# A change to a kernel

A Trainium2 kernel in Tile. Each change is traced through the code before it is run; then its result is given, and at the end why.

## The inputs

From the reference program:

~~~python
D_MODEL = 1024
BATCH = 1
SEQ = 512
DEPTH = 2
N_MIXERS = 2
N_GLA_LAYERS = (DEPTH + 1) // 2
N_SB_LAYERS = DEPTH // 2
D_FF = 2816
EPS = 1e-6
GLA_HEADS = 4
GLA_DK = D_MODEL // 2
GLA_DV = D_MODEL
GLA_HK = GLA_DK // GLA_HEADS
GLA_HV = GLA_DV // GLA_HEADS
GLA_GATE_RANK = 16
GLA_GATE_TAU = 16.0
GLA_CHUNK = 64
GLA_IN_COLS = GLA_DK + GLA_DK + GLA_DV + GLA_DV + GLA_GATE_RANK
SB_HEADS = 16
SB_HD = D_MODEL // SB_HEADS
SB_QBLOCK = 128
SB_IN_COLS = 3 * D_MODEL
kernel_name = "hybrid_gla_stickbreaking_macaron"
_drawn_inputs = setup_inputs
def setup_inputs(seed: int = 0) -> dict:
    key = jax.random.key(seed)
    ks = jax.random.split(key, 24)
    f32 = jnp.float32
    def nrm(k, shape, fan_in, gain=1.0):
        return jax.random.normal(k, shape, f32) * (gain * fan_in ** -0.5)
    def gain(k, shape):
        return 1.0 + 0.02 * jax.random.normal(k, shape, f32)
    return {
        "x": jax.random.normal(ks[0], (BATCH, SEQ, D_MODEL), f32),
        "ffn1_norm": gain(ks[1], (DEPTH, D_MODEL)),
        "ffn1_w_gate": nrm(ks[2], (DEPTH, D_MODEL, D_FF), D_MODEL),
        "ffn1_w_up": nrm(ks[3], (DEPTH, D_MODEL, D_FF), D_MODEL),
        "ffn1_w_down": nrm(ks[4], (DEPTH, D_FF, D_MODEL), D_FF),
        "mix_norm": gain(ks[5], (DEPTH, D_MODEL)),
        "ffn2_norm": gain(ks[6], (DEPTH, D_MODEL)),
        "ffn2_w_gate": nrm(ks[7], (DEPTH, D_MODEL, D_FF), D_MODEL),
        "ffn2_w_up": nrm(ks[8], (DEPTH, D_MODEL, D_FF), D_MODEL),
        "ffn2_w_down": nrm(ks[9], (DEPTH, D_FF, D_MODEL), D_FF),
        "gla_w_in": nrm(ks[10], (N_GLA_LAYERS, D_MODEL, GLA_IN_COLS), D_MODEL),
        "gla_w_gk2": nrm(ks[11], (N_GLA_LAYERS, GLA_GATE_RANK, GLA_DK), GLA_GATE_RANK),
        "gla_b_gk": 0.1 * jax.random.normal(ks[12], (N_GLA_LAYERS, GLA_DK), f32),
        "gla_o_norm": gain(ks[13], (N_GLA_LAYERS, GLA_HV)),
        "gla_w_out": nrm(ks[14], (N_GLA_LAYERS, GLA_DV, D_MODEL), GLA_DV),
        "sb_w_in": nrm(ks[15], (N_SB_LAYERS, D_MODEL, SB_IN_COLS), D_MODEL),
        "sb_w_out": nrm(ks[16], (N_SB_LAYERS, D_MODEL, D_MODEL), D_MODEL),
        "final_norm": gain(ks[17], (D_MODEL,)),
    }
def setup_inputs(seed=0):
    import zlib
    import numpy as np
    out = dict(_drawn_inputs(seed))
    spreads = {}
    factors = {'ffn1_norm': 3.835, 'ffn2_norm': 5.783, 'gla_o_norm': 15.75, 'final_norm': 8.246}
    for name, (base, spread) in spreads.items():
        noise = np.random.default_rng([zlib.crc32(name.encode()), seed]).standard_normal(out[name].shape)
        drawn = base * np.exp(spread * noise) if base else spread * noise
        out[name] = __import__('jax').numpy.asarray(drawn.astype(out[name].dtype))
    for name, factor in factors.items():
        out[name] = (out[name] * factor).astype(out[name].dtype)
    return out
~~~

## The kernel

This version passes the check below. Parts that the changes do not touch are left out, as marked.

~~~python
from contextlib import ExitStack
import numpy as np
import concourse.bass as bass
import concourse.tile as tile
from concourse import mybir
from concourse.masks import make_identity
from concourse._compat import with_exitstack
F32 = mybir.dt.float32
F32R = mybir.dt.float32r
BF16 = mybir.dt.bfloat16
U8 = mybir.dt.uint8
I32 = mybir.dt.int32
AF = mybir.ActivationFunctionType
ALU = mybir.AluOpType
PSUM = bass.MemoryType.PSUM
P = 128
T = 512
D = 1024
KD = D // P
# ... lines 20 to 26 left out
def decoder(ctx: ExitStack, tc: tile.TileContext, a: dict, out: bass.AP):
# ... lines 28 to 30 left out
    np_ = ctx.enter_context(tc.tile_pool(name="np", bufs=8))
    wp = ctx.enter_context(tc.tile_pool(name="wp", bufs=4))
    sp = ctx.enter_context(tc.tile_pool(name="sp", bufs=1))
    pp = ctx.enter_context(tc.tile_pool(name="pp", bufs=1, space=PSUM))
    banks = {"a": 2, "z": 3, "t": 2, "o": 1}
    order = "aazzztto"
    turn_ = [0]
    def psum(name, tag=None):
        if tag is None:
            tag = order[turn_[0] % 8]
            turn_[0] += 1
        return pp.tile([P, T], F32, tag=tag, bufs=banks[tag], name=name)
# ... lines 43 to 50 left out
    def two(m):
        return m.rearrange("p (h n) -> p n h", h=2)
    def four(m):
        return m.rearrange("p (h t n) -> p t n h", h=2, t=2)
    def pairs(ps):
        return ps.rearrange("p (n h) -> p n h", h=2)
    def quads(ps):
        return ps.rearrange("p (t n h) -> p t n h", t=2, h=2)
    def back_by(ps, u):
        return ps.rearrange("p (m u) -> p u m", u=u)
    def like(x, u):
        return x.rearrange("p (u m) -> p u m", u=u)
    def mm2(ps, l, r, first, last):
        mm(pairs(ps), l, two(r), first, last)
    def mm3(ps, wh, wl, mh, ml, first, last, o=pairs, m=two):
        ps, mh, ml = o(ps), m(mh), m(ml)
# ... lines 67 to 100 left out
    class Feed:
# ... lines 102 to 117 left out
        def step(self, n=1):
            while n > 0:
                if self.cur is None:
                    self.cur = self.start()
                if next(self.cur, self) is self:
                    self.cur = None
                else:
                    n -= 1
# ... lines 126 to 135 left out
    feed = Feed()
# ... lines 137 to 152 left out
    def tok(w, c0, evac, tag=None):
# ... lines 154 to 173 left out
    def back(w, r0, nf, hs, scale, nxt, late=0, tags=(None,) * 8):
# ... lines 175 to 249 left out
    def back_tok(w, r0, nf, hs, done):
# ... lines 251 to 256 left out
        def body(W):
            for i in range(NT):
                for dh in range(2):
                    ps = psum("ps_bt")
                    for f in range(nf):
                        wh, wl = W[dh * (nf // 2) + f // 2]
                        hh, hl = (quads(t)[:, i % 2, :, i // 2] for t in hs[f])
# ... lines 264 to 269 left out
    st = {}
# ... lines 271 to 278 left out
    def prep(k, gi):
        if k == 0:
            st["nh"], st["nl"] = [None] * KD, [None] * KD
        g = gT[:, gi * KD + k : gi * KD + k + 1]
        h = np_.tile([P, T], F32R, tag="xh", name="xh")
        l = np_.tile([P, T], F32R, tag="xl", name="xl")
        nc.scalar.activation(h, xs[k], AF.Copy, scale=g)
        nc.vector.scalar_tensor_tensor(
            out=l, in0=xs[k], scalar=g, in1=h.bitcast(F32), op0=ALU.mult, op1=ALU.subtract
# ... lines 288 to 290 left out
    def stats_a(tag=None):
        if st["ss"] is None:
            sums = st["sums"]
        else:
            ps = psum("ps_st", tag)
# ... lines 296 to 298 left out
        st["r4"] = rstd(sums, NT)
    def rstd(sums, n, more=None):
        v = sp.tile([P, n], F32, tag="rv", bufs=2, name="rv")
        nc.vector.tensor_scalar(
            out=v, in0=sums, scalar1=0.0 if more is None else more, scalar2=D * EPS, op0=ALU.add, op1=ALU.add
        )
        y = sp.tile([P, n], F32, tag="r4", bufs=2, name="r4")
        q = sp.tile([P, n], F32, tag="rq", bufs=2, name="rq")
        c = float(D) ** 0.5
        if n > 1:
# ... lines 309 to 311 left out
            nc.vector.tensor_scalar(
                out=y.bitcast(I32), in0=q.bitcast(I32), scalar1=-1.0, scalar2=float(0x5F3759DF), op0=ALU.mult, op1=ALU.add
            )
            for k in (1.0, 1.0, c):
                nc.vector.tensor_tensor(out=q, in0=y, in1=y, op=ALU.mult)
                nc.vector.scalar_tensor_tensor(out=q, in0=q, scalar=-0.5 * k, in1=v, op0=ALU.mult, op1=ALU.mult)
                nc.vector.scalar_tensor_tensor(out=y, in0=q, scalar=1.5 * k, in1=y, op0=ALU.add, op1=ALU.mult)
# ... lines 319 to 322 left out
        nc.vector.tensor_scalar(out=q, in0=q, scalar1=-0.5 * c, scalar2=1.5 * c, op0=ALU.mult, op1=ALU.add)
        r4 = sp.tile([P, n], F32, tag="r4", bufs=2, name="r4")
        nc.vector.tensor_tensor(out=r4, in0=y, in1=q, op=ALU.mult)
        return r4
    def stats_b(tag=None, turned=False):
        ps = psum("ps_R", tag)
        dgs = sp.tile([P, T], F32, tag="ss", name="dg")
        for i in range(NT):
            dg = dgs[:, i * P : (i + 1) * P]
            nc.vector.tensor_scalar(
                out=dg, in0=ident, scalar1=st["r4"][:, i : i + 1], scalar2=None, op0=ALU.mult
            )
            mm(ps[:, i * P : (i + 1) * P], ones, dg, True, True)
        st["R"] = sp.tile([P, T], F32, tag="sq", name="R")
        nc.vector.tensor_copy(st["R"], ps)
# ... lines 338 to 340 left out
    def two_halves(between=None, n=2):
        feed.finish()
        g = [feed.start() for _ in range(n)]
        for i in range(3):
            for x in g:
                next(x, None)
            if i == 0 and between is not None:
# ... lines 348 to 351 left out
        for evac, ps in deferred:
# ... lines 353 to 357 left out
    def act(o, i, fn, **kw):
        with tc.issue_after(st["tab"]):
            st["last"] = nc.scalar.activation(o, i, fn, **kw).ins
    class FFN:
# ... lines 362 to 364 left out
        def __init__(self, wg, wu, wd, gi, nxt, first=False, last=False):
            self.gi, self.normed, self.first = gi, False, first
            self.evac_g_, self.evac_u_ = self.evac_g, lambda ps: self.evac_u(ps, 0)
            if first:
                self.NORMED = 8
            self.defer, self.gates = [], []
            self.lead = []
            self.hs = [[] for _ in self.GROUPS]
# ... lines 373 to 375 left out
            for group, (c0, c1) in enumerate(self.GROUPS):
                slots, put = 2 * (c1 - c0), 0
                for i in range(slots):
                    c, f = c0 + i // 2, i % 2
                    if f == 0:
                        g, u = Chunk(cols(wg, c * 256, 256), KD, 256), Chunk(cols(wu, c * 256, 256), KD, 256)
                    d = self.defer if i == 0 and c == 0 else None
                    f_ = f
                    if first and c == 0:
                        g, u = (Chunk(cols(w, f * P, P), KD, P) for w in (wg, wu))
# ... lines 386 to 390 left out
                    elif c not in self.SEVEN_UP:
                        feat(g, f_, self.evac_g, defer=self.defer if first and i == 1 else d, o=quads, m=four)
                    elif f == 0:
                        feat(g, 0, self.evac_g, o=quads, m=four), feat(g, 1, self.evac_g, o=quads, m=four)
                    if c not in self.SEVEN_UP:
                        feat(u, f_, lambda ps, h=group: self.evac_u(ps, h), defer=d, o=quads, m=four)
# ... lines 397 to 407 left out
                n = 2 * (c1 - c0)
                end = group + 1 == len(self.GROUPS)
                downs = [(wd, c0 * 256, n, self.hs[group], part, nxt if end else None) for part in range(n)]
            self.count = len(feed.q) - base
            if last:
                back_tok(wd, c0 * 256, n, self.hs[group], nxt)
# ... lines 414 to 417 left out
        def seven(self, ch, group=None):
            H = T // 2
            s12, v = [None], {}
            def sums_12(t):
                s = s12[0] = self.tp.tile([P, KD, P], F32, tag="s", bufs=4, name="s12")
                nc.vector.tensor_tensor(out=s[:, 0:4], in0=t[:, 0:4, P:], in1=t[:, 4:8, P:], op=ALU.add)
                nc.vector.tensor_tensor(out=s[:, 4:8], in0=s[:, 0:4], in1=t[:, 0:4, 0:P], op=ALU.subtract)
                return s
            def sums_34(t):
                s = self.tp.tile([P, KD, P], F32, tag="s", bufs=4, name="s34")
                nc.vector.tensor_tensor(out=s[:, 0:4], in0=t[:, 0:4, 0:P], in1=t[:, 0:4, P:], op=ALU.subtract)
                nc.vector.tensor_tensor(out=s[:, 4:8], in0=t[:, 4:8, 0:P], in1=s12[0][:, 4:8], op=ALU.subtract)
                return s
            def prod(o, w, w0, b, first=True):
                for j in range(4):
                    bh, bl = b(j)
                    wh, wl = w[0][:, w0 + j], w[1][:, w0 + j]
                    for n, (l_, r_) in enumerate(((wh, bh), (wl, bh), (wh, bl))):
                        nc.tensor.matmul(
                            pairs(o), l_, r_, start=first and j + n == 0, stop=j == 3 and n == 2, skip_group_check=True
# ... lines 438 to 442 left out
            def add(o, x, y):
                nc.vector.tensor_tensor(out=o, in0=x, in1=y, op=ALU.add)
            def left(o, w):
                if group is None:
# ... lines 447 to 449 left out
            def rest(o, c):
                if group is None:
                    st["silu"] = nc.scalar.activation(o[:, c:T], o[:, c:T], AF.Silu).ins
                    self.gates.append(o)
# ... lines 454 to 456 left out
            def body_1(W):
                ax, s = W
                v["w"], v["z"], v["q"] = psum("ps_w"), psum("ps_z"), psum("ps_q")
# ... lines 460 to 463 left out
                nc.scalar.copy(v["u2"], w)
                yield
                prod(z, s, 4, lambda j: self.t_half(1, j))
                add(v["u2"], z, v["u2"])
                yield
                prod(q, s, 0, lambda j: self.t_half(0, j))
                v["c5"] = part("c5")
                nc.scalar.copy(v["c5"], q)
                yield
                prod(w, ax, 4, half(4, 0), first=False)
                left(v["o"], w)
                yield
            def body_2(W):
# ... lines 477 to 481 left out
                add(u3, y, v["u2"])
                nc.vector.tensor_tensor(out=o1[:, H:T], in0=u3, in1=v["c5"], op=ALU.add)
                yield
                prod(q, s, 4, half(4, 1), first=False)
                add(o0[:, H:T], q, v["u2"])
                rest(o0, H)
                yield
                o = v["w"][:, H:T]
                prod(o, a22, 0, lambda j: self.t_half(3, j))
                add(o1[:, 0:H], o, u3)
                rest(o1, 0)
                yield
            feed.q.append(Entry([(ch, lambda t: t[:, :, 0:P], KD, P), (ch, sums_12, KD, P)], body_1))
            feed.q.append(Entry([(ch, sums_34, KD, P), (ch, lambda t: t[:, 4:8, P:], 4, P)], body_2))
        def t_half(self, i, j):
            h, l = self.ts[2 * j + i // 2]
            c = slice(i % 2 * 256, i % 2 * 256 + 256)
            return two(h[:, c]), two(l[:, c])
        def scaled(self, k):
            t = self.tp.tile([P, T], F32, tag="t", name="xn")
            g = gT[:, self.gi * KD + k : self.gi * KD + k + 1]
            nc.vector.scalar_tensor_tensor(
                out=t, in0=xs[k], scalar=g, in1=st["R"], op0=ALU.mult, op1=ALU.mult
            )
            return t
        def cut(self, h, l, t):
            nc.scalar.copy(h, t)
            nc.vector.tensor_tensor(out=l, in0=t, in1=h.bitcast(F32), op=ALU.subtract)
            return h, l
        def normed_input(self):
            self.n, self.ts = [None] * KD, [None] * KD
            H = T // 2
            def sub(o, p, q):
                nc.vector.tensor_tensor(out=o, in0=p, in1=q, op=ALU.subtract)
            def piece(j):
                x, y = self.scaled(j), self.scaled(j + 4)
                for k, t in ((j, x), (j + 4, y)):
                    h = self.hp.tile([P, T], F32R, tag="nh", bufs=8, name="nh")
                    l = self.hp.tile([P, T], F32R, tag="nl", bufs=8, name="nl")
# ... lines 521 to 531 left out
        def sums(self):
# ... lines 533 to 536 left out
            return [lambda i=i: piece(i) for i in range(KD)]
        def evac_g(self, ps):
# ... lines 539 to 542 left out
            self.gates.append(t)
# ... lines 544 to 549 left out
        def close(self, t, group):
            h = self.hp.tile([P, T], F32R, tag="hh", name="hh")
            l = self.hp.tile([P, T], F32R, tag="hl", name="hl")
            self.hs[group].append(self.cut(h, l, t))
        def run(self, between=None):
            with tc.tile_pool(name="hp", bufs=8, reuse_waits="tile") as self.hp, tc.tile_pool(
                name="tp", bufs=5, reuse_waits="tile"
            ) as self.tp:
                st["few"] = self.hp
                new_norm()
                if self.first:
                    with tc.manual_schedule():
                        feed.entries(1)
                        stats_b(turned=True)
                        flush(self.defer)
                else:
                    two_halves(stats_a)
                    stats_b(turned=True)
                    flush(self.defer)
# ... lines 569 to 578 left out
                if between is not None:
# ... lines 580 to 584 left out
    class GLA:
        def __init__(self, w_in, w_gk2, b_gk, og, w_out, nxt):
            self.w_in, self.w_gk2, self.b_gk, self.og = w_in, w_gk2, b_gk, og
            self.defer = []
            self.q, self.k, self.b, self.v = [None] * 4, [None] * 4, [None] * 4, []
            self.gn, self.on, self.hs = [None] * KD, [None] * KD, []
            chunks = [Chunk(cols(w_in, c * 256, 256), KD, 256) for c in range(4)]
            def qk(h):
                feat(chunks[h // 2], h % 2, lambda ps: self.evac_q(h, ps), "a", self.defer if h < 2 else None)
            def kk(h):
                feat(chunks[2 + h // 2], h % 2, lambda ps: self.evac_k(h, ps), "a" if h else "z")
            qk(0), qk(1), kk(0), kk(1), qk(2), qk(3), kk(2), kk(3)
            for c in range(4):
                tok(w_in, 1024 + c * 256, lambda i, ps, c=c: self.evac_v(c, i, ps), "a")
                ch = Chunk(cols(w_in, 2048 + c * 256, 256), KD, 256)
                for f in range(2):
                    feat(ch, f, lambda ps, j=2 * c + f: self.evac_g(j, ps), "a")
            back(w_out, 0, KD, self.hs, 1.0, nxt, late=2, tags=("a", "a", "z", "z", "z", "t", "t", "o"))
        def page(self, name):
            return self.qp.tile([P, T], F32, tag="q", name=name)
        def evac_q(self, h, ps):
            self.q[h] = self.page("q")
            nc.vector.scalar_tensor_tensor(
                out=like(self.q[h], 2),
                in0=back_by(ps, 2),
                scalar=float(P) ** -0.5,
                in1=like(st["R"], 2),
# ... lines 612 to 614 left out
        def evac_k(self, h, ps):
            self.k[h] = self.page("k")
            nc.vector.tensor_tensor(
                out=like(self.k[h], 2), in0=back_by(ps, 2), in1=like(st["R"], 2), op=ALU.mult
            )
        def evac_v(self, c, i, ps):
            nc.scalar.activation(
                like(self.v[i][:, c * 256 : c * 256 + 256], 2),
                back_by(ps, 2),
                AF.Copy,
                scale=st["r4"][:, i : i + 1],
            )
        def evac_g(self, j, ps):
            self.gn[j] = self.gp.tile([P, T], F32, tag="g", name="gn")
            nc.vector.tensor_tensor(
                out=like(self.gn[j], 2), in0=back_by(ps, 2), in1=like(st["R"], 2), op=ALU.mult
# ... lines 631 to 633 left out
            nc.scalar.activation(t, g, AF.Abs)
            act(t, t, AF.Exp, scale=-1.0)
            act(t, t, AF.Ln, bias=1.0)
            nc.vector.scalar_tensor_tensor(out=t, in0=g, scalar=0.0, in1=t, op0=ALU.min, op1=ALU.subtract)
            act(t, t, AF.Exp)
            nc.vector.tensor_tensor(out=g, in0=g, in1=t, op=ALU.mult)
        def gate_weights(self):
            def fold(x, y):
                nc.vector.tensor_tensor(out=x, in0=x, in1=y, op=ALU.add)
            gr = self.ep.tile([P, KD, 16], F32, tag="e", name="gr")
# ... lines 644 to 646 left out
            for u in range(2):
# ... lines 648 to 650 left out
                nc.scalar.copy(gs[:, :, 0:16], r)
                nc.vector.tensor_tensor(
                    out=gs[:, :, 32:48], in0=r, in1=gs[:, :, 0:16].bitcast(F32), op=ALU.subtract
# ... lines 654 to 660 left out
            self.w2 = [self.gp.tile([P, T], F32R, tag="g", name="w2" + t) for t in "hl"]
            nc.scalar.copy(self.w2[0], w2)
            nc.vector.tensor_tensor(
                out=self.w2[1][0:64], in0=w2[0:64], in1=self.w2[0][0:64].bitcast(F32), op=ALU.subtract
# ... lines 665 to 676 left out
            nc.vector.tensor_tensor(out=ey[:, 0:64], in0=ident[:, 0:64], in1=ident[:, 64:P], op=ALU.add)
            self.eye = self.ep.tile([P, 32], F32, tag="eye", bufs=1, name="eye")
            nc.vector.tensor_tensor(out=self.eye, in0=ey[:, 0:32], in1=ey[:, 32:64], op=ALU.add)
# ... lines 680 to 682 left out
        def gate_low(self):
            self.psg = psum("ps_gk", "z")
            for k in range(KD):
                mm(self.psg, self.gs[k], st["h"][k], k == 0, False)
                mm(self.psg, self.gs[k], st["l"][k], False, k == KD - 1)
        def gate_logits(self):
            g, ga, (wh, wl) = self.gf, self.ga, self.w2
            nc.vector.tensor_tensor(out=g[0:48], in0=self.psg[0:48], in1=st["R"][0:48], op=ALU.mult)
            nc.scalar.copy(ga[0:48], g[0:48])
            nc.vector.tensor_tensor(out=ga[64:112], in0=g[0:48], in1=ga[0:48].bitcast(F32), op=ALU.subtract)
            self.la = []
            for i in range(NT):
                ps = psum("ps_z", "z")
                s = slice(i * P, (i + 1) * P)
# ... lines 697 to 699 left out
                nc.scalar.activation(t, ps, AF.Abs)
                act(t, t, AF.Exp, scale=-1.0)
                act(t, t, AF.Ln, bias=1.0)
                nc.vector.scalar_tensor_tensor(
                    out=t, in0=ps, scalar=0.0, in1=t, op0=ALU.min, op1=ALU.subtract
                )
                self.la.append(t)
        def decay(self, h):
            ps = psum("ps_d", "t")
# ... lines 709 to 712 left out
        def levels(self, h):
            q, k, b = self.q[h], self.k[h], self.b[h]
            S = self.S[h] = self.Ss[h % 2]
            def prepare(B):
                def halves(t):
                    r = t.rearrange("p (n two c) -> p n two c", two=2, c=B)
# ... lines 719 to 721 left out
                ref = b0[:, :, B - 1 : B].to_broadcast([P, T // (2 * B), B])
                nc.vector.tensor_tensor(out=e0, in0=ref, in1=b0, op=ALU.subtract)
                nc.vector.tensor_tensor(out=e1, in0=b1, in1=ref, op=ALU.subtract)
                act(e, e, AF.Exp)
# ... lines 726 to 728 left out
            es = []
            for B in LEVELS:
                es.append(prepare(B))
                yield
            yield
            coarse, fine = psum("ps_S", "z"), psum("ps_C", "z")
            def tile_(ps, c0, j, l, r):
                n = 1
                for d in r.shape[1:]:
                    n *= d
                o = ps[j * 32 : j * 32 + 32, c0 : c0 + n]
                if len(r.shape) == 3:
                    o = o.rearrange("p (m c) -> p m c", c=r.shape[2])
                nc.tensor.matmul(o, l, r, start=True, stop=True, skip_group_check=True)
            with tc.manual_schedule(engines={mybir.EngineType.PE}):
                for i in range(NT):
                    c = i * P
                    for j, (li, m, n) in enumerate(((0, 64, 64), (0, 64, 64), (1, 96, 32))):
                        tile_(coarse, (0, 0, T // 2)[j] + i * n, j, es[li][:, c + j * 32 : c + j * 32 + 32], es[li][:, c + m : c + m + n])
                    tile_(coarse, T // 2 + i * 32, 0, es[1][:, c : c + 32], es[1][:, c + 32 : c + 64])
                for i in range(NT):
                    for j in range(NT):
                        c = slice(i * P + j * 32, i * P + j * 32 + 32)
                        tile_(fine, i * 32, j, k[:, c], q[:, c])
                for n, B in enumerate(FINE):
                    for i in range(NT):
                        for j in range(NT):
                            c = slice(i * P + j * 32, i * P + j * 32 + 32)
                            e = es[n + 2][:, c]
                            r = e.rearrange("p (m two c) -> p m two c", two=2, c=B)[:, :, 1, :]
                            tile_(fine, P + n * 64 + i * 16, j, e, r)
            C = self.hp.tile([P, NT, 32], F32, tag="C", bufs=1, name="C")
            nc.vector.tensor_tensor(
                out=C,
                in0=fine[:, 0:P].rearrange("p (n c) -> p n c", n=NT),
                in1=self.eye.unsqueeze(1).to_broadcast([P, NT, 32]),
                op=ALU.mult,
            )
            for n, B in enumerate(FINE):
                nc.vector.copy_predicated(
                    out=C.rearrange("p n (m two c) -> p n m two c", two=2, c=B)[:, :, :, 1, :],
                    mask=self.lvl[:, n * 16 : n * 16 + 16]
                    .rearrange("p (m c) -> p m c", c=B)
                    .unsqueeze(1)
                    .to_broadcast([P, NT, 16 // B, B]),
                    data=fine[:, P + n * 64 : P + n * 64 + 64].rearrange("p (n m c) -> p n m c", n=NT, c=B),
                )
            nc.scalar.copy(S[0:64, :, 64:P], coarse[0:64, 0 : T // 2].rearrange("p (n c) -> p n c", n=NT))
            for m in (0, 64):
                nc.scalar.copy(
# ... lines 779 to 781 left out
            for j in range(NT):
                s = slice(j * 32, j * 32 + 32)
                nc.vector.tensor_copy(S[s, :, s], C[s])
        def output(self, h):
            q, k, b, v, S = self.q[h], self.k[h], self.b[h], self.v, self.S[h]
            hp, ep = self.hp, self.ep
# ... lines 788 to 790 left out
            nc.vector.tensor_tensor(
                out=kd[:, 0:n3].rearrange("p (n s) -> p n s", n=3),
                in0=bl[:, 0:3].to_broadcast([P, 3, P]),
                in1=b[:, 0:n3].rearrange("p (n s) -> p n s", n=3),
                op=ALU.subtract,
            )
            act(kd[:, 0:n3], kd[:, 0:n3], AF.Exp)
            nc.vector.tensor_tensor(out=kd[:, 0:n3], in0=kd[:, 0:n3], in1=k[:, 0:n3], op=ALU.mult)
            eb = hp.tile([P, T], F32, tag="eb", name="eb")
            act(eb, b, AF.Exp)
            el = hp.tile([P, NT], F32, tag="el", name="el")
            act(el, bl.rearrange("p n o -> p (n o)"), AF.Exp)
            nc.vector.tensor_tensor(out=eb, in0=eb, in1=q, op=ALU.mult)
            yield
            ps = psum("ps_kd", "o")
            for i in range(3):
                s = slice(i * P, (i + 1) * P)
                nc.tensor.transpose(ps[:, s], kd[:, s], ident)
            kt = hp.tile([P, n3], F32, tag="kt", name="kt")
            nc.scalar.copy(kt, ps[:, 0:n3])
            yield
            sts = []
            for i in range(3):
                ps = psum("ps_s", "o")
                mm(ps[:, 0:256], kt[:, i * P : (i + 1) * P], v[i][:, h * 256 : h * 256 + 256], True, True)
                s = hp.tile([P, 256], F32, tag="st", bufs=6, name="st")
                if i == 0:
                    nc.vector.tensor_copy(s, ps[:, 0:256])
                else:
                    nc.vector.scalar_tensor_tensor(
                        out=s, in0=sts[-1], scalar=el[:, i : i + 1], in1=ps[:, 0:256], op0=ALU.mult, op1=ALU.add
                    )
                sts.append(s)
                yield
            po = []
            for vb in range(2):
                ps = psum("ps_o", "t")
                c0 = h * 256 + vb * P
                for i in range(NT):
                    s = slice(i * P, (i + 1) * P)
                    mm(ps[:, s], v[i][:, c0 : c0 + P], S[:, i], True, i == 0)
                    if i > 0:
                        mm(ps[:, s], sts[i - 1][:, vb * P : (vb + 1) * P], eb[:, s], False, True)
                po.append(ps)
# ... lines 835 to 838 left out
                else:
                    nc.vector.tensor_tensor(out=sq, in0=sq, in1=t, op=ALU.add)
                yield
            sh, sl = (ep.tile([P, T], F32R, tag="e", name="s" + t) for t in "hl")
            nc.scalar.copy(sh, sq)
            nc.vector.tensor_tensor(out=sl, in0=sq, in1=sh.bitcast(F32), op=ALU.subtract)
            yield
            ps = psum("ps_on", "o")
# ... lines 847 to 849 left out
            nc.vector.tensor_scalar(
                out=vv, in0=ps, scalar1=1.0 / 256, scalar2=EPS, op0=ALU.mult, op1=ALU.add
            )
            y = ep.tile([P, T], F32, tag="y", bufs=2, name="y")
            act(y, vv, AF.Ln)
            act(y, y, AF.Exp, scale=-0.5)
# ... lines 856 to 858 left out
            nc.vector.tensor_scalar(out=vv, in0=vv, scalar1=-0.5, scalar2=1.5, op0=ALU.mult, op1=ALU.add)
            nc.vector.tensor_tensor(out=y, in0=y, in1=vv, op=ALU.mult)
            for vb in range(2):
                j = h * 2 + vb
                t = self.page("on")
                nc.vector.scalar_tensor_tensor(
                    out=t, in0=po[vb], scalar=self.og[:, vb : vb + 1], in1=y, op0=ALU.mult, op1=ALU.mult
                )
                self.on[j] = t
            yield
        def close(self, h):
            for j in (2 * h, 2 * h + 1):
                nc.vector.tensor_tensor(out=self.on[j], in0=self.on[j], in1=self.gn[j], op=ALU.mult)
                hh = self.gp.tile([P, T], F32R, tag="g", name="oh")
                hl = self.qp.tile([P, T], F32R, tag="q", name="ol")
                nc.scalar.copy(hh, self.on[j])
                nc.vector.tensor_tensor(out=hl, in0=self.on[j], in1=hh.bitcast(F32), op=ALU.subtract)
                self.hs.append((hh, hl))
        def run(self):
            with ExitStack() as es:
                self.qp = es.enter_context(tc.tile_pool(name="qp", bufs=12, reuse_waits="tile"))
                self.gp = es.enter_context(tc.tile_pool(name="gp", bufs=8, reuse_waits="tile"))
                vp = es.enter_context(tc.tile_pool(name="vp", bufs=1, reuse_waits="tile"))
                self.hp = es.enter_context(tc.tile_pool(name="hp2", bufs=2, reuse_waits="tile"))
                self.ep = es.enter_context(tc.tile_pool(name="ep", bufs=4, reuse_waits="tile"))
                self.v = [vp.tile([P, D], F32, name=f"v{i}") for i in range(NT)]
                self.S = [None] * 4
                self.Ss = [vp.tile([P, NT, P], F32, name=f"S{i}") for i in range(2)]
                for S in self.Ss:
                    nc.gpsimd.memset(S, 0.0)
                new_norm()
                exp_ln_tables(st["silu"])
                self.gate_weights()
                self.one = vp.tile([P, P], F32R, name="one")
                nc.gpsimd.memset(self.one.bitcast(F32), 1.0)
                two_halves()
                stats_a("t")
                self.gate_low()
                feed.step(1)
                stats_b("t")
                flush(self.defer)
                feed.step(1)
                self.gate_logits()
                feed.entries(1)
                self.decay(0)
                self.decay(1)
                prev = None
                for h in range(4):
                    if h == 1:
                        self.decay(2)
                        self.decay(3)
                    for n, _ in enumerate(self.levels(h)):
                        feed.step(1)
                        if prev is not None and n >= 1:
                            next(prev, None)
                            if n == 4:
                                feed.step(1)
                    if prev is not None:
                        for n, _ in enumerate(prev):
                            if h < 3 or n == 0:
                                feed.step(1)
                        self.close(h - 1)
                    prev = self.output(h)
                while feed.pos < self.end:
                    feed.step(1)
                feed.finish()
                for n, _ in enumerate(prev):
                    if n < 6:
                        feed.step(1)
                self.close(3)
# ... lines 929 to 939 stand in the diff
                    ch = Chunk(cols(w_in, o + p * P, P), KD, P)
# ... lines 941 to 1008 stand in the diff
                        data1=l[:, c][:, ::-1],
                        initial=0.0,
# ... lines 1011 to 1024 stand in the diff
                    for i in range(j, NT):
                        yb, yc = self.BK[i]
                        nc.tensor.transpose(ps[:, c0 : c0 + P], ys[yb][:, yc + j * P : yc + (j + 1) * P], ident)
                        c0 += P
                t = self.hp.tile([P, w], F32, tag=f"w{bk}", name="wt")
                act(t, ps[:, 0:w], AF.Exp)
# ... lines 1031 to 1037 stand in the diff
                for e in range(2):
                    c = (2 * p + e) * 64
                    nc.tensor.matmul(
                        po[e * 64 : e * 64 + 64, j * P : T],
                        self.v[j][:, c : c + 64],
                        self.wt[p, e][bk][:, c0 : c0 + n],
                        start=j == 0,
                        stop=j == 3,
                    )
            h = self.op.tile([P, T], F32R, tag="oh", name="oh")
            l = self.op.tile([P, T], F32R, tag="ol", name="ol")
            nc.scalar.copy(h, po)
            nc.vector.tensor_tensor(out=l, in0=po, in1=h.bitcast(F32), op=ALU.subtract)
            self.hs.append((h, l))
        def run(self):
# ... lines 1053 to 1059 stand in the diff
                self.idb = vp.tile([P, P], BF16, name="idb")
                self.negm = vp.tile([P, P], BF16, name="negm")
                nc.vector.tensor_copy(self.idb, ident)
                nc.gpsimd.dma_start(self.negm, a["c_neg"])
                new_norm()
                exp_ln_tables(st["silu"])
                two_halves()
                stats_a("t")
                feed.step(2)
# ... lines 1069 to 1094 stand in the diff
    def ffn(n, i, gi, nxt, **kw):
        phases.append(FFN(a[f"ffn{n}_w_gate"][i], a[f"ffn{n}_w_up"][i], a[f"ffn{n}_w_down"][i], gi, nxt, **kw))
    xt = {}
    def to_tokens(tp):
        st["tp"] = tp
        fin = st["fin"] = tp.tile([P, D], F32, tag="s", bufs=4, name="fin")
        nc.gpsimd.dma_start(fin, a["final_norm"].partition_broadcast(P))
        for hf in range(2):
            ps = [psum("ps_T") for _ in range(NT)]
            for m in range(4):
                for i in range(NT):
                    nc.tensor.transpose(
                        ps[i][:, m * P : (m + 1) * P], xs[hf * 4 + m][:, i * P : (i + 1) * P], ident
                    )
            for i in range(NT):
                xt[i, hf] = xs[hf * 4 + i]
                nc.scalar.copy(xt[i, hf], ps[i])
    def last(dh, i, ps):
        x = xt[i, dh]
        nc.vector.scalar_tensor_tensor(
            out=like(x, 2), in0=back_by(ps, 2), scalar=0.5, in1=like(x, 2), op0=ALU.mult, op1=ALU.add
        )
        fin = st["fin"]
        sq = st["sq"][:, 2 * i + dh : 2 * i + dh + 1]
        nc.scalar.activation(ps, x, AF.Square, accum_out=sq)
        rows = out[0, i * P : (i + 1) * P]
        if dh == 0:
            st["xf"] = st["tp"].tile([P, T], F32, tag="s", bufs=4, name="xf")
            nc.vector.tensor_tensor(out=st["xf"], in0=x, in1=fin[:, 0:T], op=ALU.mult)
            return
        r = rstd(sq, 1, st["sq"][:, 2 * i : 2 * i + 1])
        nc.vector.scalar_tensor_tensor(out=x, in0=x, scalar=r, in1=fin[:, T:D], op0=ALU.mult, op1=ALU.mult)
        nc.sync.dma_start(rows[:, T:D], x)
        nc.scalar.activation(st["xf"], st["xf"], AF.Copy, scale=r)
        nc.scalar.dma_start(rows[:, 0:T], st["xf"])
    ffn(1, 0, 0, lambda k: prep(k, 2), first=True)
    phases.append(
        GLA(a["gla_w_in"][0], a["gla_w_gk2"][0], a["gla_b_gk"], gT[:, 48:50], a["gla_w_out"][0], lambda k: prep(k, 4))
    )
    phases[-1].end = len(feed.q) - 2
    ffn(2, 0, 4, lambda k: prep(k, 1))
    ffn(1, 1, 1, lambda k: prep(k, 3))
    phases.append(SB(a["sb_w_in"][0], a["sb_w_out"][0], lambda k: prep(k, 5)))
    phases[-1].end = len(feed.q) - 2
    ffn(2, 1, 5, last, last=True)
    with tc.tile_pool(name="ip", bufs=1) as ip, tc.manual_schedule():
        f1 = phases[0]
        lead = f1.lead
        x0, raws = {}, []
        gls = [ip.tile([P, P], F32, name=f"gl{n}") for n in range(2)]
        def rows_of(hf):
            for i in range(NT):
                x0[i, hf] = ip.tile([P, T], F32, name=f"x0_{i}_{hf}")
                nc.sync.dma_start(x0[i, hf], a["x"][0, i * P : (i + 1) * P, hf * T : (hf + 1) * T])
        def first_weights(hf):
            s = slice(hf * 4, hf * 4 + 4)
            for c in lead[:2]:
                if hf == 0:
                    c.t = ip.tile([P, KD, P], F32, tag="raw0", bufs=4, name="raw0")
                nc.sync.dma_start(c.t[:, s], c.src[:, s])
        def gains(n, names):
            row = n * 16
            for nm in names:
                r = a[nm].rearrange("l (k p) -> (l k) p", p=P)
                nc.scalar.dma_start(gls[n][row : row + r.shape[0]], r)
                row += r.shape[0]
# ... lines 1161 to 1174 left out
        W = []
        for _ in range(2):
            W.append(tuple(wp.tile([P, KD, P], F32R, tag="w" + t, bufs=4, name="w" + t) for t in "hl"))
        px = [psum("ps_x", t) for t in "aazz"]
        pg, pu = psum("ps_f", "z"), None
        idle = psum("ps_i", "o")
        sums = [ip.tile([P, NT], F32, name=f"sums{hf}") for hf in range(2)]
        nh, nl = [], []
        def fill(n):
            for _ in range(n):
# ... lines 1185 to 1193 left out
        def high(k):
            nh.append(np_.tile([P, T], F32R, tag="xh", name="xh"))
            nc.scalar.activation(nh[k], px[k], AF.Copy, scale=gT[:, k : k + 1])
        def low(k):
            nl.append(np_.tile([P, T], F32R, tag="xl", name="xl"))
            nc.vector.scalar_tensor_tensor(
                out=nl[k], in0=px[k], scalar=gT[:, k : k + 1], in1=nh[k].bitcast(F32), op0=ALU.mult, op1=ALU.subtract
            )
        def w_high(n, hf):
            s = slice(hf * 4, hf * 4 + 4)
            nc.scalar.copy(W[n][0][:, s], lead[n].t[:, s])
        def w_low(n, hf):
            s = slice(hf * 4, hf * 4 + 4)
            nc.vector.tensor_tensor(
                out=W[n][1][:, s], in0=lead[n].t[:, s], in1=W[n][0][:, s].bitcast(F32), op=ALU.subtract
            )
        def keep(*ks):
            for k in ks:
                if k % 4 < 2:
                    nc.scalar.copy(xs[k], px[k])
                else:
                    nc.vector.tensor_copy(xs[k], px[k])
        def prod(n, k):
            mm3((pg, pu)[n], W[n][0][:, k], W[n][1][:, k], nh[k], nl[k], k == 0, k == KD - 1, quads, four)
# ... lines 1218 to 1220 left out
        ps = psum("ps_g", "t")
# ... lines 1222 to 1235 left out
        px += [psum("ps_x", t) for t in "tt"]
# ... lines 1237 to 1246 left out
        pu = psum("ps_f", "o")
# ... lines 1248 to 1251 left out
        px += [psum("ps_x", t) for t in "aa"]
# ... lines 1253 to 1258 left out
        for k in range(4, KD):
# ... lines 1260 to 1262 left out
        for k in range(4, KD):
            prod(1, k)
        f1.defer += [(f1.evac_g_, pg), (f1.evac_u_, pu)]
# ... lines 1266 to 1268 left out
        ps = psum("ps_g", "z")
# ... lines 1270 to 1272 left out
        st["sums"] = sp.tile([P, NT], F32, tag="rq", bufs=2, name="sums")
        nc.vector.tensor_tensor(out=st["sums"], in0=sums[0], in1=sums[1], op=ALU.add)
# ... lines 1275 to 1277 left out
        feed.pos = 2
# ... lines 1279 to 1296 left out
def kernel(**inputs):
# ... lines 1298 to 1303 left out
    for name, v in host.items():
        arrays[f"in_{name}_dram"] = v
        args[name] = nc.dram_tensor(
            f"in_{name}_dram", v.shape, mybir.dt.from_np(v.dtype), kind="ExternalInput"
# ... lines 1308 to 1313 left out
~~~

## The check

Each version is built for the chip and then run in the instruction-level simulator with its race detector on. The run must end, and the outputs must be finite and agree with the reference within bounds. A version can fail by a data race, a semaphore race, a deadlock, NaN or inf, wrong values, a read of memory that it has not written, or a refusal by the build. The simulator fills memory that was never written with NaN and refuses most reads of bytes that still belong to an earlier tile. Tile gives a tile its slot at its first write; tiles of one tag take their slots in the order in which the code first writes them, while other ready work may be reordered; a deadlock over slots is found when the kernel is built. The race detector takes semaphore waits and drains, with what follows from them, as order. Queue order serves between TensorE's matmuls and transposes, except in the row-tile case below; on another engine it does not order a compute instruction's write after an earlier compute instruction's read, whatever the distance. It also counts as data races, when nothing orders them, two engines on one PSUM bank and 32-partition quadrant, reads included; two matmuls from different row tiles of one tiling mode into one bank and quadrant; and two Pool instructions in which different Q7 cores both read or both write the same 16 partitions, the cores being counted from each operand's start partition. A wait on an engine's compute instruction covers its earlier compute instructions. Most reads of SBUF or PSUM bytes last written under another tensor's name are refused, padding included.

## Change 1, to the kernel above

~~~diff
--- before.py
+++ after.py
@@ -929,11 +929,12 @@
                 feed.entries(self.end + 2 - feed.pos)
                 turn_[0] = 0
     class SB:
-        BK = {3: (0, 0), 2: (1, 0), 1: (2, 0), 0: (2, 256)}
-        WID = (512, 384, 384)
+        BK = {3: (0, 0), 2: (1, 0), 0: (1, 384), 1: (2, 0)}
+        WID = (512, 512, 256)
         TW = (512, 512, 256)
+        FEED = ((1, 1, 2, 1, 1),) + ((1, 1, 1, 1, 1),) * 5 + ((1, 1, 1, 1, 0), (1, 1, 1, 1, 1))
         def __init__(self, w_in, w_out, nxt):
-            self.defer, self.qk, self.hs = [], {}, []
+            self.defer, self.q, self.k, self.hs = [], {}, {}, []
             def pair(p):
                 d = self.defer if p == 0 else None
                 for o, evac in ((0, self.evac_q), (D, self.evac_k)):
@@ -941,68 +942,83 @@
                     feat(ch, 0, lambda ps, evac=evac: evac(p, ps), "a", d)
             def vals(c):
                 tok(w_in, 2 * D + c * 256, lambda i, ps: self.evac_v(c, i, ps), "z" if c == 0 else "a")
-            pair(0), vals(0), pair(1), pair(2), vals(1), pair(3), pair(4), vals(2)
-            pair(5), pair(6), vals(3), pair(7)
-            back(w_out, 0, KD, self.hs, 1.0, nxt, late=2, tags=("a", "a", "z", "z", "z", "t", "t", "o"))
+            pair(0), vals(0), pair(1), pair(2), vals(1), pair(3), pair(4), pair(5), vals(2)
+            pair(6), pair(7), vals(3)
+            back(w_out, 0, KD, self.hs, 1.0, nxt, late=2, tags=("a", "z", "z", "z", "t", "t", "o", "a"))
         def evac_v(self, c, i, ps):
-            nc.scalar.activation(
-                like(self.v[i][:, c * 256 : c * 256 + 256], 2),
-                back_by(ps, 2),
-                AF.Copy,
-                scale=st["r4"][:, i : i + 1],
-            )
+            nc.vector.tensor_scalar(
+                out=like(self.v[i][:, c * 256 : c * 256 + 256], 2),
+                in0=back_by(ps, 2),
+                scalar1=st["r4"][:, i : i + 1],
+                scalar2=None,
+                op0=ALU.mult,
+            )
+        def parts(self, t, tag):
+            h, l = (self.qp.tile([P, T], F32R, tag=tag + x, name=tag + x) for x in "hl")
+            nc.scalar.copy(h, t)
+            nc.vector.tensor_tensor(out=l, in0=t, in1=h.bitcast(F32), op=ALU.subtract)
+            return h, l
         def evac_q(self, p, ps):
-            t = self.qp.tile([P, T], F32, tag="n", bufs=2, name="n")
+            t = self.qp.tile([P, T], F32, tag="n", name="n")
             nc.vector.scalar_tensor_tensor(
                 out=like(t, 2), in0=back_by(ps, 2), scalar=0.125, in1=like(st["R"], 2), op0=ALU.mult, op1=ALU.mult
             )
-            for e in range(2):
-                own, oth = slice(e * 64, e * 64 + 64), slice(64 - e * 64, 128 - e * 64)
-                m = self.qp.tile([P, T], F32R, tag="mq", name="mq")
-                nc.scalar.copy(m[own], t[own])
-                nc.vector.tensor_tensor(out=m[oth], in0=t[own], in1=m[own].bitcast(F32), op=ALU.subtract)
-                self.qk[p, e, "q"] = m
+            self.q[p] = self.parts(t, "q")
         def evac_k(self, p, ps):
-            t = self.qp.tile([P, T], F32, tag="n", bufs=2, name="n")
-            nc.vector.tensor_tensor(out=like(t, 2), in0=back_by(ps, 2), in1=like(st["R"], 2), op=ALU.mult)
-            for e in range(2):
-                own, oth = slice(e * 64, e * 64 + 64), slice(64 - e * 64, 128 - e * 64)
-                m = self.qp.tile([P, T], F32R, tag="kh", name="kh")
-                l = self.qp.tile([P, T], F32R, tag="kl", name="kl")
-                nc.scalar.copy(m[own], t[own])
-                nc.vector.tensor_copy(m[oth], t[own])
-                nc.vector.tensor_tensor(out=l[own], in0=t[own], in1=m[own].bitcast(F32), op=ALU.subtract)
-                nc.vector.tensor_copy(l[oth], l[own].bitcast(F32))
-                self.qk[p, e, "k"] = (m, l)
-        def weights_log(self, p, e):
-            m = self.qk[p, e, "q"]
-            kh, kl = self.qk[p, e, "k"]
-            self.ys[p, e] = ys = [None] * 3
-            for bk, tiles in ((1, (2,)), (2, (1, 0)), (0, (3,))):
-                ps = psum("ps_z", "z")
-                w = self.WID[bk]
-                def add(o_, l_, r_, first, last=False):
-                    nc.tensor.matmul(o_, l_, r_, start=first, stop=last, skip_group_check=True)
-                for n_, i in enumerate(tiles):
-                    c0, n = self.BK[i][1], max(2, i + 1) * P
-                    ts_ = slice(i * P, (i + 1) * P)
-                    add(ps[:, c0 : c0 + n], m[:, ts_], kh[:, 0:n], n_ == 0)
-                    add(ps[:, c0 : c0 + n], m[:, ts_], kl[:, 0:n], False)
-                m0 = P if bk == 2 else w - P
-                nb = (w - m0) // P
-                add(
-                    ps[:, m0:w].rearrange("p (n s) -> p n s", n=nb),
-                    self.idb,
-                    self.negm.unsqueeze(1).to_broadcast([P, nb, P]),
-                    False,
-                    True,
-                )
-                r = self.hp.tile([P, w], F32, tag=f"r{bk}", name="r")
-                l = self.hp.tile([P, w], F32, tag=f"l{bk}", bufs=1, name="l")
-                nc.scalar.activation(l, ps[:, 0:w], AF.Softplus)
-                nc.vector.memset(r, 0.0)
-                for i in tiles:
-                    c = slice(self.BK[i][1], self.BK[i][1] + (i + 1) * P)
+            t = self.qp.tile([P, T], F32, tag="n", name="n")
+            nc.vector.tensor_tensor(
+                out=t.rearrange("p (e h m) -> p e h m", e=2, h=2),
+                in0=ps.rearrange("p (m e h) -> p e h m", e=2, h=2),
+                in1=st["R"].rearrange("p (h m e) -> p e h m", h=2, e=2),
+                op=ALU.mult,
+            )
+            self.k[p] = self.parts(t, "k")
+        def logits(self, p):
+            (qh, ql), (kh, kl) = self.q[p], self.k[p]
+            a, b = [psum("ps_z", "z") for _ in range(2)], [psum("ps_z", t) for t in "zt"]
+            c = psum("ps_z", "t")
+            self.banks = [(a[e], b[e], c[:, e * 256 : e * 256 + 256]) for e in range(2)]
+            def add(o, l, r, first=False):
+                nc.tensor.matmul(o, l, r, start=first, stop=False, skip_group_check=True)
+            with tc.manual_schedule(engines={mybir.EngineType.PE}):
+                for both in (
+                    ((0, 3, a[0], 0, True), (1, 3, a[1], 0, True)),
+                    ((0, 2, b[0], 0, True), (1, 2, b[1], 0, True)),
+                    ((0, 1, c, 0, True), (1, 0, b[1], 384, False)),
+                    ((0, 0, b[0], 384, False), (1, 1, c, 256, False)),
+                ):
+                    for n_, (x, y) in enumerate(((qh, kh), (ql, kh), (qh, kl))):
+                        for e, i, ps, c0, first in both:
+                            r, n = slice(e * 64, e * 64 + 64), (i + 1) * P
+                            add(
+                                pairs(ps[:, c0 : c0 + n]),
+                                x[r, i * P : i * P + P],
+                                two(y[r])[:, 0 : n // 2],
+                                first and n_ == 0,
+                            )
+                diag = [t[:, 384:512].rearrange("p (n s) -> p n s", n=1) for t in a]
+                diag += [t[:, 256:512].rearrange("p (n s) -> p n s", n=2) for t in b]
+                diag.append(c.rearrange("p (n two s) -> p n two s", two=2, s=P)[:, :, 1])
+                for both in ((0, 1), (4, 3), (1, 0), (2, 4), (3, 2)):
+                    for g, d in enumerate(both):
+                        r, o = slice(g * 64, g * 64 + 64), diag[d]
+                        add(o, self.idb[r], self.negm[r].unsqueeze(1).to_broadcast([64, o.shape[1], P]))
+        def chain(self, p, e, bk):
+            if bk == 0:
+                self.ys[p, e] = [None] * 3
+            ps, w = self.banks[e][bk], self.WID[bk]
+            r = self.hp.tile([P, w], F32, tag=f"r{bk}", name="r")
+            l = self.hp.tile([P, w], F32, tag=f"l{bk}", bufs=1, name="l")
+            nc.scalar.activation(l, ps[:, 0:w], AF.Abs)
+            act(l, l, AF.Exp, scale=-1.0)
+            act(l, l, AF.Ln, bias=1.0)
+            if bk == 2:
+                nc.vector.tensor_scalar(out=r, in0=ps[:, 0:w], scalar1=0.0, scalar2=None, op0=ALU.max)
+            else:
+                nc.scalar.activation(r, ps[:, 0:w], AF.Relu)
+            for i, (b, c0) in self.BK.items():
+                if b == bk:
+                    c = slice(c0, c0 + (i + 1) * P)
                     nc.vector.tensor_tensor_scan(
                         out=l[:, c][:, ::-1],
                         data0=r[:, c][:, ::-1],
@@ -1011,14 +1027,13 @@
                         op0=ALU.add,
                         op1=ALU.add,
                     )
-                nc.vector.tensor_tensor(out=r, in0=ps[:, 0:w], in1=l, op=ALU.subtract)
-                ys[bk] = r
-                yield
+            nc.vector.tensor_tensor(out=r, in0=ps[:, 0:w], in1=l, op=ALU.subtract)
+            self.ys[p, e][bk] = r
         def weights(self, p, e):
             ys = self.ys.pop((p, e))
             self.wt[p, e] = wt = []
             for bk, blocks in ((0, (0,)), (1, (1, 3)), (2, (2,))):
-                ps = psum("ps_T", "t")
+                ps = psum("ps_T", "o")
                 w = self.TW[bk]
                 c0 = 0
                 for j in blocks:
@@ -1031,7 +1046,7 @@
                 wt.append(t)
                 yield
         def values(self, p):
-            po = psum("ps_oT", "o")
+            po = psum("ps_oT", "a")
             for j in range(NT):
                 bk, c0 = ((0, 0), (1, 0), (2, 0), (1, 384))[j]
                 n = T - j * P
@@ -1053,7 +1068,7 @@
             with ExitStack() as es:
                 vp = es.enter_context(tc.tile_pool(name="vp2", bufs=1, reuse_waits="tile"))
                 self.op = es.enter_context(tc.tile_pool(name="op", bufs=8, reuse_waits="tile"))
-                self.qp = es.enter_context(tc.tile_pool(name="qp2", bufs=4, reuse_waits="tile"))
+                self.qp = es.enter_context(tc.tile_pool(name="qp2", bufs=2, reuse_waits="tile"))
                 self.hp = es.enter_context(tc.tile_pool(name="hp3", bufs=2, reuse_waits="tile"))
                 self.v = [vp.tile([P, D], F32, name=f"w{i}") for i in range(NT)]
                 self.ys, self.wt = {}, {}
@@ -1069,26 +1084,32 @@
                 stats_b("t")
                 flush(self.defer)
                 feed.step(4)
-                steps = [3] * 12 + [2, 1, 1, 2, 2]
-                for s in range(17):
-                    p, e = divmod(s, 2)
-                    q, f = divmod(s - 1, 2)
-                    n = steps[s]
-                    if s < 16:
-                        for i, _ in enumerate(self.weights_log(p, e)):
-                            if i == 1:
-                                feed.step(1)
-                                n -= 1
-                    if s > 0:
-                        for i, _ in enumerate(self.weights(q, f)):
-                            if i < 2 and n > 0:
-                                feed.step(1)
-                                n -= 1
-                        feed.step(n)
-                        if f == 1:
-                            self.values(q)
-                    else:
-                        feed.step(n)
+                ahead = None
+                for p, n in enumerate(self.FEED + ((1, 1, 1),)):
+                    last_ = p == len(self.FEED)
+                    if not last_:
+                        self.logits(p)
+                        own = iter([(e, bk) for e in range(2) for bk in range(3)])
+                    for g in range(3):
+                        if not last_:
+                            for e, bk in [next(own) for _ in range((1, 1, 2)[g])]:
+                                self.chain(p, e, bk)
+                        if ahead is not None:
+                            next(ahead)
+                        feed.step(n[g])
+                    if not last_:
+                        self.chain(p, *next(own))
+                    if p > 0:
+                        self.values(p - 1)
+                    if last_:
+                        break
+                    self.chain(p, *next(own))
+                    own = self.weights(p, 0)
+                    for g in range(3):
+                        next(own)
+                        if g < 2:
+                            feed.step(n[3 + g])
+                    ahead = self.weights(p, 1)
                 feed.entries(self.end + 2 - feed.pos)
                 turn_[0] = 0
     phases = []
~~~

### Trace

1. The hunks, in the diff's order.
- Tables: i=0 moves to bank 1, column 384; `WID = (512, 512, 256)`; new `FEED`.
- Feed order and the `back` tags change.
- `evac_v` moves to VectorE.
- `parts` writes whole high and low tiles (tags qh, ql, kh, kl); `evac_k` permutes columns.
- `logits` issues 64-row matmuls into five PSUM tiles (z, z, z, t, t).
- `chain` uses Abs/Exp/Ln plus relu in place of Softplus plus memset.
- `weights` takes tag "o", `values` tag "a".
- `qp2` drops to bufs 2.
- The `run` loop is rewritten.

2. Key layout. With the pairs convention of `back_by(ps, 2)`, PSUM column 2n+H holds token 256H+n. In `evac_k`, `in0` column 4m+2e+h has n = 2m+e, so token 256h+2m+e. The R view `(h m e)` reads index 256h+2m+e, the same token. The output lands at t[256e+128h+m], so t[256e+j] holds token 2j+e. Then `two(y[r])[:, 0 : n // 2]` streams tokens 2j+e, and `pairs` puts them at column 2j+e: natural order, keys 0..n-1. The shapes are [64, n/2, 2] in and [128, n/2, 2] out. The token order of `evac_q` is unchanged and natural.

3. Logit placement. a[e] holds i=3 in columns 0:512. b[e] holds i=2 in 0:384 and i=0 in 384:512. c holds i=1, head 0 in 0:256 and head 1 in 256:512. This matches `BK` and `WID`. The start flag is set once per bank, on its first matmul. The Trainium skill (PSUM) states that a matmul without the flag overwrites where the written-bit is clear, so b columns 384:512 and c columns 256:512 start clean. The three products qh·kh, ql·kh, qh·kl drop only low·low.

4. Mask counts. `diag` indices are a0=0, a1=1, b0=2, b1=3, c=4. Rows 0:64 (g=0) go to 0, 4, 1, 2, 3; rows 64:128 (g=1) go to 1, 3, 0, 4, 2. Each bank gets both halves of the identity once. The diagonal columns are a 384:512, b 256:384 and 384:512, c 128:256 and 384:512, all correct. Zero columns of the half identity add 0.

5. Row tiles on one bank. With `r = slice(e * 64, e * 64 + 64)`, head 0 is row tile 0 and head 1 is row tile 64, in one tiling mode. Every output covers all 128 partitions, so all four quadrants. Which banks are written from both tiles?
- c: `(0, 1, c, 0, True)` from tile 0, then `(1, 1, c, 256, False)` from tile 64.
- a[0]: data from tile 0, mask `(0, 1)` from tile 0, mask `(1, 0)` from tile 64.
- a[1]: data and first mask from tile 64, second mask from tile 0.
- b[0] and b[1]: likewise from both tiles.

The PE order around c is: group 3 ends c(0), b1(64); group 4 begins b0(0), c(64). Two matmuls separate the last c product of tile 0 from the first of tile 64. The check says queue order does not serve across row tiles and gives no allowance for distance. The Trainium skill (PSUM) states that different row tiles cannot use one bank at once, that software must synchronise them, and that disjoint columns in one bank and quadrant still collide.

6. Is there a wait that closes step 5? Group 3 and group 4 read the same tiles qh, ql, kh, kl, which were already awaited in group 1, so no new cross-engine wait falls between them. Even such a wait would not cover an earlier PE instruction unless the other engine had waited on it, and no reader of these banks runs before `chain`. The two writes into c touch disjoint columns (0:256 and 256:512), so no byte dependency joins them. Tile gives two TensorE instructions queue order only, and two row tiles writing one bank is the case it leaves to the author. `tc.manual_schedule(engines={mybir.EngineType.PE})` fixes issue order; no semaphore or drain is printed inside the block. The pair c(0), c(64) at p=0 is therefore unordered on every schedule: a PSUM bank conflict. The mask pairs on a[0], a[1], b[0], b[1] repeat it.

7. Comparison with the GLA `tile_` code. There `l` and `r` span all 128 partitions and only the output partition `j * 32` varies: column tiles, which may share a bank. The old SB matmuls were also full-row. Neither bears on step 6.

8. PSUM slots. `logits` takes all three z and both t slots. The six `chain` calls of pair p come before `logits(p+1)` and need nothing later, so the slots free. `weights` cycles the single o slot, each tile freed by its Exp. `values` takes one a slot while a feed entry can hold the other; both free without depending on later a tiles. No cycle.

9. `chain` values. l = ln(1+exp(-|z|)), r = relu(z); the scan adds r and l from the right, so it accumulates softplus(z), as the old zero plus Softplus did. Masked entries give about 0. Then r = z − l. ScalarE and VectorE both read c (head 0 and head 1 slices); Tile serialises two engines on one bank within a tensor. `weights` reads ys[1] columns 384:512 for i=0, j=0, and ys[2] 128:256 for i=1, j=1, all written.

10. SBUF slots. Tags r0..r2 have bufs 2: r(p,0) is read by `weights(p, 0)` in the same trip. r(p,1) bank bk is read at `next(ahead)` for g=bk in trip p+1, before r(p+1,1). At g=2 the chains are (0,2) and (1,0); (1,0) needs the slot of r0(p,1), but `weights` bank 0 reads all i, so r1 and r2 as well; r0(p,1) is read for j=0..3, with the last read in the g=2 step of `ahead`, written after chain (1,0). Block lists: g=2 handles j=2, reading i=2,3, so r0(p,1). Chain (p+1,1,0) waits for that slot; the transposes need only the o slot and older data, and ready work may be reordered. The Exp freeing o and w2(p,1) needs the slot of w2(p−1,1), freed by `values(p-1)`, issued earlier. No cycle shown, though it leans on reordering.

11. Feed timing. `FEED` rows give 6, 5, 5, 5, 5, 5, 4, 5 steps. The yields per entry lie in `feat` and `tok`, whose lines are left out, so the arrival of pair p+1 before `logits(p+1)` and the fit with two q/k slots cannot be counted.

12. Weighing. Layouts, masks and start flags agree with the reference arithmetic. Steps 10 and 11 leave a build-time slot deadlock possible but not shown. Step 6 is certain from the printed lines: banks written from row tiles 0 and 64 with only queue order between them, first met on c in `logits(0)`. The forecast is a data race reported as a PSUM bank conflict.

Verdict before the run: it fails with a data race (chance of passing: 20 in 100).

### Result

The version failed with a data race.

~~~text
PsumBankConflict: PSUM bank conflict (core 0): PE WRITE(ps_z_13535) and the earlier PE WRITE(ps_z_13535) both use PSUM bank 7, partitions 0-31, and nothing orders them: the earlier instruction is PE instruction #8411 and engine PE is only synchronized with PE instructions through #8370. PSUM collision: two Tensor Engine matmuls from different row tiles (stationary operands at SBUF partitions 0 and 64, tiling mode 64x128) write the same PSUM bank quadrant (partitions 0-127 and 0-127) without ordering. The PE array runs different row tiles of one tiling mode concurrently; on trn2 this is NRT error 1004 (PSUM_COLLISION) at 4 or more fp32 columns per matmul and silently wrong sums at 1-2 columns.
Prior Instruction I-13554 :  PE Matmult out=[dt.float32@ps_z_13535_set:[[512, 128], [1, 256]]] in=[dt.float32r@kl_13440_set:[[512, 64], [1, 128], [256, 2]], dt.float32r@qh_13433_set+128:[[512, 64], [1, 128]]] start_tensor_calc=False stop_tensor_calc=False tile_size=(64, 128) tile_position=(0, 0) 
Current Instruction I-13557 :  PE Matmult out=[dt.float32@ps_z_13535_set+256:[[512, 128], [1, 256]]] in=[dt.float32r@kh_13439_set+32768:[[512, 64], [1, 128], [256, 2]], dt.float32r@qh_13433_set+32896:[[512, 64], [1, 128]]] start_tensor_calc=False stop_tensor_calc=False tile_size=(64, 128) tile_position=(64, 0) 
~~~

## Trying a fix

Steps 5 and 6 found this fault. I-13554 is head 0's last write into `c`, I-13557 head 1's first at column 256: bank 7, row tiles 0 and 64, waits only through #8370. Each bank needs one row tile, so `c` must split and each head must mask its own banks from both identity halves.

~~~diff
--- before.py
+++ after.py
@@ -977,6 +977,6 @@
             (qh, ql), (kh, kl) = self.q[p], self.k[p]
             a, b = [psum("ps_z", "z") for _ in range(2)], [psum("ps_z", t) for t in "zt"]
-            c = psum("ps_z", "t")
-            self.banks = [(a[e], b[e], c[:, e * 256 : e * 256 + 256]) for e in range(2)]
+            c = [psum("ps_z", t) for t in "ot"]
+            self.banks = [(a[e], b[e], c[e]) for e in range(2)]
             def add(o, l, r, first=False):
                 nc.tensor.matmul(o, l, r, start=first, stop=False, skip_group_check=True)
@@ -985,6 +985,6 @@
                     ((0, 3, a[0], 0, True), (1, 3, a[1], 0, True)),
                     ((0, 2, b[0], 0, True), (1, 2, b[1], 0, True)),
-                    ((0, 1, c, 0, True), (1, 0, b[1], 384, False)),
-                    ((0, 0, b[0], 384, False), (1, 1, c, 256, False)),
+                    ((0, 1, c[0], 0, True), (1, 0, b[1], 384, False)),
+                    ((0, 0, b[0], 384, False), (1, 1, c[1], 0, True)),
                 ):
                     for n_, (x, y) in enumerate(((qh, kh), (ql, kh), (qh, kl))):
@@ -997,14 +997,12 @@
                                 first and n_ == 0,
                             )
-                diag = [t[:, 384:512].rearrange("p (n s) -> p n s", n=1) for t in a]
-                diag += [t[:, 256:512].rearrange("p (n s) -> p n s", n=2) for t in b]
-                diag.append(c.rearrange("p (n two s) -> p n two s", two=2, s=P)[:, :, 1])
-                for both in ((0, 1), (4, 3), (1, 0), (2, 4), (3, 2)):
-                    for g, d in enumerate(both):
-                        r, o = slice(g * 64, g * 64 + 64), diag[d]
-                        add(o, self.idb[r], self.negm[r].unsqueeze(1).to_broadcast([64, o.shape[1], P]))
+                for x, y in ((self.idb, self.negm), (self.idw, self.negw)):
+                    for j, c0, nb in ((0, 384, 1), (1, 256, 2), (2, 128, 1)):
+                        for e in range(2):
+                            r = slice(e * 64, e * 64 + 64)
+                            o = self.banks[e][j][:, c0 : c0 + nb * P].rearrange("p (n s) -> p n s", n=nb)
+                            add(o, x[r], y[r].unsqueeze(1).to_broadcast([64, nb, P]))
         def chain(self, p, e, bk):
-            if bk == 0:
-                self.ys[p, e] = [None] * 3
+            self.ys.setdefault((p, e), [None] * 3)
             ps, w = self.banks[e][bk], self.WID[bk]
             r = self.hp.tile([P, w], F32, tag=f"r{bk}", name="r")
@@ -1077,4 +1075,9 @@
                 nc.vector.tensor_copy(self.idb, ident)
                 nc.gpsimd.dma_start(self.negm, a["c_neg"])
+                self.idw = vp.tile([P, P], BF16, name="idw")
+                self.negw = vp.tile([P, P], BF16, name="negw")
+                for own, oth in ((slice(0, 64), slice(64, P)), (slice(64, P), slice(0, 64))):
+                    nc.vector.tensor_copy(self.idw[own], ident[oth])
+                    nc.vector.tensor_copy(self.negw[own], self.negm[oth])
                 new_norm()
                 exp_ln_tables(st["silu"])
@@ -1090,5 +1093,5 @@
                     if not last_:
                         self.logits(p)
-                        own = iter([(e, bk) for e in range(2) for bk in range(3)])
+                        own = iter([(0, 2), (0, 0), (0, 1), (1, 0), (1, 1), (1, 2)])
                     for g in range(3):
                         if not last_:
~~~

Every logit bank is now written by one row tile, masks included, so queue order suffices. Head 0's i=1 tile borrows the single "o" slot; its chain now runs first and frees it before `next(ahead)` needs it, and its r2 slot was freed by `weights(p-1, 0)`. Two swapped tiles add 512 bytes per partition, less than `qp2` gave back. Left-out feed lines and values not yet compared remain the risk, but passing is likelier. Chance of passing: 77 in 100.

The patched version passed the check.

The run confirms that the split and the per-head masks clear the reported race; it was not made on a chip. The fault is cured with no wait between the two row tiles. The patch gives up the shared `c` and head 0's old chain order, takes one more PSUM slot per pair and issues 12 mask matmuls per pair where change 1 issued 10. As `c[0]` now shares the single "o" slot with `weights`, the two also wait for each other's tiles there. One correction: I-13554 is not "head 0's last write into `c`", only its last product there; mask `(4, 3)` wrote `c` from row tile 0 later. Likewise "Each bank needs one row tile" is stricter than the rule: a real wait between the two row tiles' writes would also do.

## Why change 1 failed

The rule stands in the message and in the Trainium skill (PSUM): row tiles of one tiling mode must not write one bank and quadrant unordered, disjoint columns included. Before the change the SB logit and mask matmuls used all 128 rows, so queue order served.

A chip is exposed too: that page reports error 1004 for such writes at 4 or more fp32 columns per matmul; these two write 256 each. Whether these two overlap in time on a chip was not tested.

The trace in hindsight. Steps 5 and 6 decided it and named the very pair reported. One sentence of step 10 does not hold: r(p,1) of bank bk is not read only at g=bk and before r(p+1,1). Each step of `weights` reads the r tiles of every i from j up, so r0(p,1) is read at g=0, 1 and 2, last after chain (p+1,1,0) is written, as the step itself goes on to say.

The mask pairs of step 6 were not reached by the failing run; in the patched version each head's masks stay in its own row tile. Step 11 rested on left-out lines of `feat` and `tok`, and step 10 leaned on reordering. The failing version built, which settles the slot deadlock doubt for it. The patched version reorders the chains and has `logits` take the "o" slot as well; it built and passed with `FEED` unchanged, which settles the feed timing in the simulator.

To carry over. When a change turns full-row matmuls into row tiles, list each PSUM bank and quadrant with the row tiles that write it. Any bank and quadrant written from two row tiles of one tiling mode needs a wait or an explicit drain between them, or each row tile needs a bank or quadrant of its own, because queue order, a manual schedule and disjoint columns do not order the writes.
